# A change to a kernel

A Trainium2 kernel in Tile. Each change is traced through the code before it is run; then its result is given, and at the end why.

## The inputs

From the reference program:

~~~python
D_MODEL = 1024
BATCH = 1
SEQ = 1024
DEPTH = 1
CTX_LEN = 256
GRID_W = 64
D_MIX = D_MODEL
DN_HEAD_DIM = 128
DN_WIDTH = D_MIX // 2
DN_HEADS = DN_WIDTH // DN_HEAD_DIM
DN_CHUNK = 64
RG_WIDTH = D_MIX - DN_WIDTH
RG_BLOCKS = 8
RG_BLOCK_DIM = RG_WIDTH // RG_BLOCKS
RG_C = 8.0
CONV_K = 4
CONV_PAD_L = 2
N_GROUPS = 4
EXPERTS_PER_GROUP = 8
N_EXPERTS = N_GROUPS * EXPERTS_PER_GROUP
TOP_K = 2
D_EXPERT = D_MODEL // 4
DEEP_ALPHA = (2 * DEPTH) ** 0.25
DEEP_BETA = (8 * DEPTH) ** -0.25
LN_EPS = 1e-5
NORM_EPS = 1e-6
SPLITS = (3 * DN_WIDTH, 4 * DN_WIDTH, 4 * DN_WIDTH + 2 * DN_HEADS, 4 * DN_WIDTH + 4 * DN_HEADS,
          4 * DN_WIDTH + 4 * DN_HEADS + RG_WIDTH)
D_IN = 4 * DN_WIDTH + 4 * DN_HEADS + 2 * RG_WIDTH
kernel_name = "hybrid_deltanet_rglru_hmoe_dit"
_first_inputs = setup_inputs
_narrow_inputs = setup_inputs
~~~

The reference program's inputs, by name, type and shape:

~~~text
x: float32 [1, 1024, 1024]
c: float32 [1, 1024]
ctx: float32 [1, 256, 1024]
c_ctx: float32 [1024]
w_ada: float32 [1, 1024, 6144]
b_ada: float32 [1, 6144]
w_in: float32 [1, 1024, 3088]
conv_qkv_w: float32 [1, 4, 1536]
dn_a_log: float32 [1, 2, 4]
dn_dt_bias: float32 [1, 2, 4]
dn_onorm_w: float32 [1, 128]
rg_conv_w: float32 [1, 4, 512]
rg_conv_b: float32 [1, 512]
rg_wa: float32 [1, 2, 8, 64, 64]
rg_ba: float32 [1, 2, 512]
rg_wi: float32 [1, 2, 8, 64, 64]
rg_bi: float32 [1, 2, 512]
rg_lambda: float32 [1, 2, 512]
w_out: float32 [1, 1024, 1024]
ln_g: float32 [1, 2, 1024]
ln_b: float32 [1, 2, 1024]
router_wg: float32 [1, 1024, 4]
router_bg: float32 [1, 4]
router_we: float32 [1, 1024, 32]
router_be: float32 [1, 32]
w_e_gate: float32 [1, 32, 1024, 256]
w_e_up: float32 [1, 32, 1024, 256]
w_e_down: float32 [1, 32, 256, 1024]
~~~

## The kernel

This version passes the check below. Parts that the changes do not touch are left out, as marked.

~~~python
from contextlib import ExitStack
import numpy as np
import concourse.bass as bass
import concourse.tile as tile
from concourse import mybir
from concourse.masks import make_identity
from concourse._compat import with_exitstack
F32 = mybir.dt.float32
F32R = mybir.dt.float32r
I32 = mybir.dt.int32
AF = mybir.ActivationFunctionType
ALU = mybir.AluOpType
AX = mybir.AxisListType
PSUM = bass.MemoryType.PSUM
DRAM = bass.MemoryType.DRAM
P = 128
D = 1024
KT = D // P
NL = 1024
# ... lines 20 to 28 left out
def plan():
    blocks, runs = [], {}
    for b, pieces in enumerate(SHAPE):
# ... lines 32 to 42 left out
    for r in range(32):
        (base, s1), (base2, n2) = (runs[r] + [[runs[r][0][0] + runs[r][0][1], 0]])[:2]
        assert len(runs[r]) <= 2
        ranks.append((base, s1, base2 - s1 - base, s1 + n2))
    several = [b for b, p in enumerate(blocks) if len(p) > 1]
    assert several == list(range(several[0], len(blocks)))
    only = np.full((4, len(several), 128), 8192, dtype=np.float32)
    for j, b in enumerate(several):
        for i, (r, o, n) in enumerate(blocks[b]):
            only[i, j, o:o + n] = 0
    return blocks, ranks, several[0], np.ascontiguousarray(only.transpose(2, 0, 1).reshape(128, -1))
BLOCKS, RANKS, ONE, ONLY = plan()
NBLK = len(BLOCKS)
GROUPS = (0, 2), (2, 4), (6, 2)
PRI = 200
# ... lines 58 to 62 left out
XB, YH = 3, 12
WDVE, RY = (0, 1, 2, 3), 1
SQA, ORP, ZP, YLP = set(range(6, 8)), set(range(0, 8)), set(range(0, 8)), set(range(4, 8))
# ... lines 66 to 72 stand in the diff
         router_wg, router_bg, router_we, router_be, w_up, w_down, ranks, only, out):
    nc = tc.nc
    cst = ctx.enter_context(tc.tile_pool(name="cst", bufs=1))
    cas = ExitStack()
    ca = cas.enter_context(tc.tile_pool(name="ca", bufs=1))
    psx = [None, None, 0, 0]
    def psum_phase(nm, nj):
        if psx[0]:
            psx[0].close()
        psx[0] = ExitStack()
        psx[1] = psx[0].enter_context(tc.tile_pool(name=f"ps{nm}{nj}", bufs=1, space=PSUM, reuse_waits="tile"))
# ... lines 84 to 86 left out
    hp = hps.enter_context(tc.tile_pool(name="hp", bufs=1, side="right"))
    early = ExitStack()
    sb = early.enter_context(tc.tile_pool(name="early", bufs=1))
    def pm():
        return psx[1].tile([P, 512], F32, name="pm", tag="pm", bufs=psx[2])
# ... lines 92 to 94 left out
    def small(shape, name):
        return little[0].tile(shape, F32, name=name, tag=name, bufs=little[1])
    def rsqrt(o, v, n, add=0.0, kind=""):
# ... lines 98 to 112 left out
    half = cst.tile([P, 4], F32, name="half")
    nc.gpsimd.memset(half, -0.5)
    def rsqrt_pool(o, v, mul, add, kind=""):
# ... lines 116 to 122 left out
        nc.gpsimd.tensor_tensor(o, u, half[:, 0:n], op=ALU.pow)
# ... lines 124 to 127 left out
    def paired(t, t0, n):
        if t0 < 1024:
            v = t[:, 0:NL].rearrange("p (a r c) -> p a r c", r=4, c=64)
            return [v[:, :, 0:4:3, :] if t0 == 0 else v[:, ::-1, 2:0:-1, :]]
        v = t[:, NL:NT].rearrange("p (r c) -> p r c", c=64)
        return [v[:, 0:4:3, :], v[:, 2:0:-1, :]]
    ident = cst.tile([P, P], F32, name="ident")
    make_identity(nc, ident)
    sel32 = ca.tile([P, 32], F32, name="sel32")
    nc.vector.tensor_reduce(sel32, ident.rearrange("p (g r) -> p r g", r=32), axis=AX.X, op=ALU.add)
# ... lines 138 to 140 left out
    nc.sync.dma_start(cc[0:8, :], c[0].rearrange("(k p) -> k p", p=P))
    nc.sync.dma_start(cc[8:16, :], c_ctx.rearrange("(k p) -> k p", p=P))
    xt = {}
# ... lines 144 to 149 stand in the diff
    cT = ca.tile([P, KT, 32], F32, name="cT")
    nc.vector.memset(cT, 0.0)
    nc.vector.tensor_copy(cT[:, :, 0:2], p0[:, 0:16].rearrange("p (s k) -> p k s", s=2))
    w_ada_v = w_ada[0].rearrange("(k p) n -> p k n", p=P)
    ada = []
    def ada_rows(n):
        w = sb.tile([P, KT, 512], F32, name="wada", tag="wada", bufs=2)
        ada.append(nc.sync.dma_start(w, w_ada_v[:, :, n * 512:(n + 1) * 512]))
        if n == 0:
            for t in (8, 9):
                xt[t] = sb.tile([P, D], F32, name="xt", tag="xt", bufs=6)
                nc.sync.dma_start(xt[t], ctx_in[0, (t - 8) * P:(t - 7) * P, :])
        pr = pm()
        for k in range(KT):
            g = k % 4
            nc.tensor.matmul(pr[32 * g:32 * g + 32, :], cT[:, k, :], w[:, k, :], start=k < 4, stop=k >= 4)
        r = sb.tile([P, 512], F32, name="rows", tag="rows", bufs=2)
        nc.vector.tensor_copy(r, pr)
# ... lines 168 to 170 left out
    nc.tensor.transpose(p0[:, 16:64], br, ident[0:48, 0:48])
# ... lines 172 to 189 left out
    GT = (256, 512, 512)
    hhi = [hp.tile([P, KT, n], F32R, name=f"hhi{i}") for i, n in enumerate(GT)]
    hlo = [hp.tile([P, KT, n], F32R, name=f"hlo{i}") for i, n in enumerate(GT)]
# ... lines 193 to 197 left out
    for tiles in ((8, 9), (0, 1), (2, 3), (4, 5), (6, 7)):
        mv = sb.tile([P, 2, 2], F32, name="mv", tag="mv", bufs=3)
        for j in range(2):
            st = sb.tile([P, 2, 6], F32, name="st", tag="st", bufs=3)
# ... lines 202 to 218 left out
    for gi, (tiles, t0) in enumerate((((8, 9), 1024), ((0, 1, 2, 3), 0), ((4, 5, 6, 7), 512))):
# ... lines 220 to 223 left out
        for k in range(KT):
            pt = pm()
# ... lines 226 to 315 left out
    early.close()
    wps = ExitStack()
    wp = wps.enter_context(tc.tile_pool(name="wp", bufs=1, side="right"))
    main = ExitStack()
    sb = main.enter_context(tc.tile_pool(name="main", bufs=1))
    def g5(tag, n=NT, bufs=1):
        return sb.tile([P, n], F32, name=tag, tag=tag, bufs=bufs)
    w_in_v = w_in[0].rearrange("(k p) n -> p k n", p=P)
    unit = [0]
    def split_w(src, kk, n):
        raw = wp.tile([P, kk, n], F32, name="wraw", tag="wraw", bufs=PA["WRB"])
        s = nc.sync.dma_start(raw, src)
        if len(ada) < ADAN:
            ada.append(later(s, lastx if RAWX else ada[3]))
        hi = wp.tile([P, kk, n], F32R, name="whi", tag="whi", bufs=2)
        lo = wp.tile([P, kk, n], F32R, name="wlo", tag="wlo", bufs=2)
        i = unit[0]
        unit[0] += 1
        (nc.vector.tensor_copy if i in PA["HIV"] else nc.scalar.copy)(hi, raw)
        (nc.vector if i in PA["LOV"] else nc.gpsimd).tensor_tensor(lo, raw, hi.bitcast(F32), op=ALU.subtract)
        return hi, lo
# ... lines 337 to 349 stand in the diff
        pr = p.rearrange("p (r l) -> p r l", l=L)
        yr = yy.rearrange("p (r l) -> p r l", l=L)
        if bias is None:
            (nc.vector.tensor_scalar_mul if unit[0] in PA["C1V"] else nc.scalar.mul)(yr, pr, w(2))
        else:
            if unit[0] in PA["C1V"]:
                nc.vector.tensor_scalar(yr, pr, w(2), bias, op0=ALU.mult, op1=ALU.add)
            else:
                nc.scalar.activation(yr, pr, AF.Identity, bias=bias, scale=w(2))
        for j in (1, 0, 3):
            s = j - 2
            if s < 0:
                yo, xi = yr[:, :, -s:L], pr[:, :, 0:L + s]
            else:
                yo, xi = yr[:, :, 0:L - s], pr[:, :, s:L]
            nc.vector.scalar_tensor_tensor(yo, xi, w(j), yo, op0=ALU.mult, op1=ALU.add)
    def act_paired(dst, src, t0, n, func):
        d = paired(dst, t0, n)
        if t0 < 1024:
            nc.scalar.activation(d[0], src.rearrange("p (a b c) -> p a b c", b=2, c=64), func)
        else:
            for i in range(2):
                nc.scalar.activation(d[i], src[:, i * P:(i + 1) * P].rearrange("p (b c) -> p b c", c=64), func)
    dsc = ctx.enter_context(tc.tile_pool(name="dsc", bufs=1, space=DRAM))
# ... lines 374 to 395 left out
    done = set()
# ... lines 397 to 404 left out
        while name not in done:
            advance()
    tiles = {}
    def prep_a(h):
        kT = tiles[h, "k"]
        pss = pm()
        sq = g5("t5", bufs=2)
# ... lines 412 to 418 left out
        def tok(src, name):
            dst = g5("t5", bufs=2)
            for m0, m1 in ((0, 4), (4, 8), (8, 10)):
                pt = pm()
# ... lines 423 to 444 left out
        for d in range(2):
# ... lines 446 to 451 left out
            s_ = b if d else inu
# ... lines 453 to 475 left out
        if PA["PSS"]:
            pss = pm()
        sq = g5("t5", bufs=2)
# ... lines 479 to 505 left out
    def prep_b(h, At, bn0, inu):
# ... lines 507 to 542 left out
        ys = []
        for d in range(2):
            py = pm()
# ... lines 546 to 591 left out
    def ada_late():
        for n in range(8):
            pr = pj()
# ... lines 595 to 638 left out
        for gi, src in enumerate((rg_wa, rg_wi)):
# ... lines 640 to 689 left out
    def rg_out(j):
# ... lines 691 to 705 left out
        done.add(f"Y{j}")
        nc.sync.dma_start(yd[:, j, :], y)
    def z_gate(h):
        b_ = PA["ZB"][h]
        need(dict(q="A3", v="A3", a="B2", s="B3")[b_])
        zT = dict(q=lambda: g5("qT", NL), v=lambda: g5("vT")[:, 0:NL], a=lambda: g5("A", bufs=2)[:, 0:NL], s=lambda: g5("s4", NL, 2))[b_]()
# ... lines 712 to 715 left out
    side = ada_late()
    rest_ = [dict(x=rg, z=z_gate, g=rg_out)[c_[0]](int(c_[1])) for c_ in PA["ORD"].split()]
    nu_ = 0
    for w in [head(h) for h in range(4)] + rest_:
        for _ in w:
            nu_ += 1
            for _ in range(PA["ADV2"] if "B2" in done else PA["ADV1"]):
                advance()
            if nu_ > PA["A0"]:
                for _ in range(PA["PER"]):
# ... lines 726 to 731 stand in the diff
    cas.close()
    psx[0].close()
# ... lines 734 to 739 stand in the diff
    wo = ctx.enter_context(tc.tile_pool(name="wo", bufs=1, reuse_waits="tile"))
    fin = ExitStack()
    sb = fin.enter_context(tc.tile_pool(name="fin", bufs=1))
    def iota(name, w, pattern, base, cm, shape=None):
# ... lines 744 to 757 left out
    NONE = float(4 * NL)
    valw = rc.tile([P, 2, 2, 8], F32, name="valw")
    vi = rc.tile([P, 16], I32, name="vi")
    nc.gpsimd.iota(vi, pattern=[[0, 2], [-P, 8]], base=P * 7 - 4 * NL, channel_multiplier=1)
    nc.gpsimd.tensor_copy(valw[:, 0].rearrange("p k s -> p (k s)"), vi)
    rbias = rc.tile([P, 36], F32, name="rbias")
# ... lines 764 to 767 left out
    onl = rc.tile([P, 4, NBLK - ONE], F32, name="onl")
    nc.scalar.dma_start(onl, only.rearrange("p (i b) -> p i b", i=4))
    nc.gpsimd.tensor_scalar(onl, onl, NONE, None, op0=ALU.add)
    p1 = [ps.tile([P, 2, 2, P], F32, name=f"p1_{i}") for i in range(2)]
    p2 = ps.tile([P, 4, P], F32, name="p2")
    p3 = [ps.tile([P, 4, P], F32, name=f"p3_{d}") for d in range(2)]
    more = [ps, 0]
    def pf(use=None):
        if use == 2:
            return more[0].tile([P, 512], F32, name="pu", tag="pu", bufs=1 if more[0] is ps else 2)
        more[1] += 1
        i = more[1] % 2 if use is None else use
        return pfp.tile([P, 512], F32, name="pf", tag=f"pf{i}")
    def fetch(p, context=False):
        slot = 2 - p if context else p % 3
        w = 512 if context else 768
        t = sc.tile([P, 4, w], F32, name=f"st{slot}", tag=f"st{slot}")
        for h in range(4):
            nc.sync.dma_start(t[:, h, :], (spillc if context else spill)[h][:, p, :])
        return t
    def bcast(src, name):
# ... lines 789 to 799 stand in the diff
    def prepare():
        g1 = sb.tile([P, D], F32, name="g1", tag="h2", bufs=B_H2)
        nc.sync.dma_start(g1, md[:, 0:D].to_broadcast([P, D]))
        for i, k in enumerate((4, 5, 6, 7, 0, 1, 2, 3)):
            raw = sb.tile([P, D], F32, name="wor", tag="x1", bufs=XB)
            nc.sync.dma_start(raw, w_out[0, k * P:(k + 1) * P, :])
# ... lines 806 to 813 stand in the diff
        w["r"] = sb.tile([P, KT, 36], F32, name="wr")
        nc.sync.dma_start(w["r"][:, :, 0:4], router_wg[0].rearrange("(k p) g -> p k g", p=P))
        nc.sync.dma_start(w["r"][:, :, 4:36], router_we[0].rearrange("(k p) e -> p k e", p=P))
# ... lines 817 to 822 left out
        shb = sb.tile([P, KT, P], F32, name="shb", tag="hT", bufs=B_HT)
        nc.vector.tensor_copy(shb, mod2[:, 0, :, None].to_broadcast([P, KT, P]))
        yield 2
        pt = pf(2)
        for k in range(KT):
            nc.tensor.matmul(pt[:, 64:100], shb[:, k, :], w["r"][:, k, :], start=k == 0, stop=k == KT - 1)
        nc.vector.tensor_tensor(rbias, rbias, pt[:, 64:100], op=ALU.add)
        nc.vector.tensor_tensor(w["r"], w["r"], mod2[:, 1, :, None].to_broadcast([P, KT, 36]), op=ALU.mult)
    onw = cst.tile([P, 1], F32, name="onw")
# ... lines 832 to 843 stand in the diff
            nc.vector.scalar_tensor_tensor(x1[:, cs], x1[:, cs], a, pw, op0=ALU.mult, op1=ALU.add, **more_)
    def rest():
        for p in range(7, -1, -1):
            ts_ = slice(p * P, (p + 1) * P)
            yr = sb.tile([P, 4, P], F32, name="yr", tag="z", bufs=B_Z)
            nc.sync.dma_start(yr, yd[:, :, ts_])
            x1 = sb.tile([P, D], F32, name="x1", tag="x1", bufs=XB)
            for b in range(2):
                c0 = 64 * (p if (p + b) % 2 == 0 else 15 - p)
                nc.sync.dma_start(x1[64 * b:64 * b + 64, :], x[0, c0:c0 + 64, :])
            yh = sb.tile([P, 4, P], F32R, name="yh", tag="yh", bufs=B_Y)
            yl = sb.tile([P, 4, P], F32R, name="yl", tag="yl", bufs=B_Y)
            nc.scalar.copy(yh, yr)
            nc.gpsimd.tensor_tensor(yl, yr, yh.bitcast(F32), op=ALU.subtract)
            yield 2
            yield from project(yh, yl, 1, x1, ALPHA)
            nc.scalar.dma_start(xd[ts_, :], x1)
            yield RY
    def finish(p):
        ts_ = slice(p * P, (p + 1) * P)
        yh = sb.tile([P, 4, P], F32R, name="yh", tag="yh", bufs=B_Y)
        yl = sb.tile([P, 4, P], F32R, name="yl", tag="yl", bufs=B_Y)
        z = sb.tile([P, 4, P], F32, name="z", tag="z", bufs=B_Z)
        nc.sync.dma_start(z, zd[:, :, ts_])
        x1 = sb.tile([P, D], F32, name="x1", tag="x1", bufs=XB)
        nc.sync.dma_start(x1, xd[ts_, :])
        o = o_[p]
        sq = sb.tile([P, 4, P], F32, name="sq", tag="sq", bufs=B_SQ)
# ... lines 872 to 875 left out
        else:
            nc.scalar.activation(sq, o, AF.Square)
            nc.vector.tensor_reduce(ms, sq, axis=AX.X, op=ALU.add)
# ... lines 879 to 881 left out
        pt = pf(1)
        for h in range(4):
            nc.tensor.transpose(pt[:, h * P:(h + 1) * P], o[:, h, :], ident)
        if p in ZP:
            nc.scalar.activation(sq, pt.rearrange("p (h f) -> p h f", f=P), AF.Identity, scale=onw)
            nc.gpsimd.tensor_tensor(z, z, sq, op=ALU.mult)
        else:
            nc.vector.scalar_tensor_tensor(z, pt.rearrange("p (h f) -> p h f", f=P), onw, z, op0=ALU.mult, op1=ALU.mult)
        nc.scalar.copy(yh, z)
        (nc.gpsimd if p in YLP else nc.vector).tensor_tensor(yl, z, yh.bitcast(F32), op=ALU.subtract)
        yield 2
        sums = small([P, 3], "sums")
        yield from project(yh, yl, 0, x1, 1.0, sums)
        h2 = sb.tile([P, D], F32, name="h2", tag="h2", bufs=B_H2)
        nm = small([P, 1], "nmx")
        nc.gpsimd.tensor_scalar(nm, sums[:, 0:1], sums[:, 1:2], -1.0 / D, op0=ALU.add, op1=ALU.mult)
# ... lines 898 to 905 stand in the diff
        rs = stds(x1, nm, h2, ALPHA * ALPHA * LN_EPS, "h")
        nb = small([P, 1], "nb2")
        nc.gpsimd.tensor_tensor(nb, nm, rs, op=ALU.mult)
        nc.scalar.activation(h2, x1, AF.Identity, bias=nb, scale=rs)
        nc.scalar.dma_start(h2d[ts_, :], h2)
        normed.add(p)
        yield YH
        hT = sb.tile([P, KT, P], F32, name="hT", tag="hT", bufs=B_HT)
        for b in range(2):
            pt = pf(2)
            for k in range(4):
                nc.tensor.transpose(pt[:, k * P:(k + 1) * P], h2[:, (4 * b + k) * P:(4 * b + k + 1) * P], ident)
            nc.scalar.copy(hT[:, 4 * b:4 * b + 4, :], pt.rearrange("p (k f) -> p k f", f=P))
            yield 1
        pr = pf(2)
        for k in range(KT):
# ... lines 922 to 928 stand in the diff
        nc.scalar.activation(t, v, AF.Square, bias=nm, accum_out=var)
        rsqrt_pool(rs, var, 1.0 / D, eps, kind)
        return rs
# ... lines 932 to 939 stand in the diff
                    with tc.high_priority(a[2]):
                        a[1] = clock[0] + (next(a[0]) or 1)
                except StopIteration:
                    active.remove(a)
    S = [None] * 4
    st = {}
    for q in ((1, 0), (1, 1), (0, 0), (0, 1), (0, 2)):
        st[q] = fetch(q[1], q[0])
        if q == (1, 1):
            start(prepare())
            tick()
    def scan_step(step):
        first, last = step == 0, step == 19
        lat = step >= 4
        t = step - 4 if lat else step
# ... lines 955 to 957 left out
        s_ = st[not lat, p]
        hf = [slice(64 * ((t + d) % 2), 64 * ((t + d) % 2) + 64) for d in range(2)]
        ab = t % 2
        part = lambda h, name, c0, n=64: s_[:, h, OFF[name] + c0:OFF[name] + c0 + n]
# ... lines 962 to 989 left out
        for i, hh in enumerate(pairs):
# ... lines 991 to 996 left out
            if lat:
                for j, h in enumerate(hh):
                    nc.scalar.mul(vn[:, h, :], p1[i][:, j, 1, :], scol[:, h, 0, ab, m:m + 1])
            yield
        if not last:
            for i, hh in enumerate(pairs):
# ... lines 1003 to 1015 left out
        if lat:
            for i, hh in enumerate(pairs):
                for j, h in enumerate(hh):
                    for d in range(2):
# ... lines 1020 to 1041 stand in the diff
        return rt.tile(shape, dt, name=name, tag=name, bufs=bufs)
    O = T_([P, 2, 8, 4, 8], "O")
    Of = O.rearrange("p k m g e -> p k m (g e)")
    OO = T_([P, 8, 32], "OO")
    pos = T_([P, 8, 32], "pos")
    load = T_([P, 32], "load")
    first, places = [], []
# ... lines 1049 to 1055 stand in the diff
        V.tensor_reduce(mx, v, axis=AX.X, op=ALU.max)
        k = T_([P, nt, n], name + "k")
        V.tensor_tensor(k, v, mx[:, :, None].to_broadcast([P, nt, n]), op=ALU.is_ge)
        V.tensor_tensor(k, k, down8[:, None, 0:n].to_broadcast([P, nt, n]), op=ALU.mult)
        km = T_([P, nt], name + "km")
        V.tensor_reduce(km, k, axis=AX.X, op=ALU.max)
        V.tensor_tensor(k, k, km[:, :, None].to_broadcast([P, nt, n]), op=ALU.is_equal)
        return k, mx
    def choose(s0, n):
        ss = slice(s0, s0 + n)
        G, E4 = lgt[:, 256 + 4 * s0:256 + 4 * (s0 + n)].rearrange("p (m g) -> p m g", g=4), lgt[:, 32 * s0:32 * (s0 + n)].rearrange("p (m e) -> p m e", e=8)
        o1_, m1_ = first_max(E4, 8, 4 * n, "a")
        og, gmx = first_max(G, 4, n, "g")
        yield
        e2 = T_([P, 4 * n, 8], "e2")
        V.scalar_tensor_tensor(e2, o1_, -1e30, E4, op0=ALU.mult, op1=ALU.add)
        o2_, m2_ = first_max(e2, 8, 4 * n, "b")
        yield
        for k, o in enumerate((o1_, o2_)):
            V.tensor_tensor(O[:, k, ss], og[:, :, :, None].to_broadcast([P, n, 4, 8]), o.rearrange("p (m g) e -> p m g e", g=4), op=ALU.mult)
        V.tensor_tensor(OO[:, ss], Of[:, 0, ss], Of[:, 1, ss], op=ALU.add)
        dg = T_([P, n, 4], "dg")
        V.tensor_tensor(dg, G, gmx[:, :, None].to_broadcast([P, n, 4]), op=ALU.subtract)
        nc.scalar.activation(dg, dg, AF.Exp)
        ex = T_([P, n, 4], "ex")
        e1 = T_([P, n], "e1")
        V.tensor_tensor(ex, m2_.rearrange("p (m g) -> p m g", g=4), m1_.rearrange("p (m g) -> p m g", g=4), op=ALU.subtract)
        V.tensor_tensor(ex, ex, og, op=ALU.mult)
        V.tensor_reduce(e1, ex, axis=AX.X, op=ALU.add)
        nc.scalar.activation(e1, e1, AF.Exp)
        yield
        pg = T_([P, n], "pg")
        V.tensor_reduce(pg, dg, axis=AX.X, op=ALU.add)
        V.scalar_tensor_tensor(pg, e1, 1.0, pg, op0=ALU.add, op1=ALU.mult)
# ... lines 1090 to 1095 stand in the diff
        kcol = T_([32, 1], "kcol")
        kd_ = T_([32, 32], "kd_")
# ... lines 1098 to 1114 stand in the diff
    def split(slot, n, name, s0, T_=T_, ge=None):
        ge = T_([P, 2, n, 32], name + "ge") if ge is None else ge
        sk, ski, hii = T_([P, 2, n], name + "sk"), T_([P, 2, n], name + "ski", I32), T_([P, 2, n], name + "hii", I32)
        slo, shi = T_([P, 2, n], name + "slo"), T_([P, 2, n], name + "shi")
        V.tensor_tensor(ge, slot[:, None].to_broadcast([P, 2, n, 32]), Of[:, :, s0:s0 + n], op=ALU.mult)
        V.tensor_reduce(sk, ge, axis=AX.X, op=ALU.add)
        V.tensor_copy(ski, sk)
        V.tensor_scalar(hii, ski, 7, None, op0=ALU.arith_shift_right)
        V.tensor_copy(shi, hii)
        V.tensor_scalar(ski, ski, 127, None, op0=ALU.bitwise_and)
        V.tensor_copy(slo, ski)
        return slo, shi
    def slots(s0, n):
        slot, ge = T_([P, n, 32], "slot"), T_([P, n, 32], "sge")
        p_ = pos[:, s0:s0 + n]
        V.tensor_tensor(ge, p_, bc(kv[:, 1, :], n), op=ALU.is_ge)
        V.tensor_tensor(slot, p_, bc(kv[:, 0, :], n), op=ALU.add)
        V.tensor_tensor(ge, ge, bc(kv[:, 2, :], n), op=ALU.mult)
        V.tensor_tensor(slot, slot, ge, op=ALU.add)
        V.tensor_tensor(ge, p_, bc(kv[:, 3, :], n), op=ALU.is_ge)
# ... lines 1135 to 1141 stand in the diff
        for k in range(2):
            V.tensor_tensor(alo[:, k], io128[:, None, :].to_broadcast([P, n, P]), slo[:, k, :, None].to_broadcast([P, n, P]), op=ALU.is_equal)
        for j in range(2):
            V.tensor_tensor(bv[:, :, :, j, :], bh, valw[:, j, :, s0:s0 + n, None].to_broadcast([P, 2, n, NBLK]), op=ALU.mult)
        return alo, bv
    def table(alo, bv, n, o, start, stop):
        m = 2 * bv.shape[-1]
        for k in range(2):
            for s in range(n):
# ... lines 1151 to 1181 stand in the diff
        pc = before(s0, n)
        yield
# ... lines 1184 to 1216 stand in the diff
    for i, b in enumerate(ORDER):
# ... lines 1218 to 1250 stand in the diff
    for a in xgs:
        nc.gpsimd.memset(a, 0.0)
    route_last()
    ri, wslot = rows_of(ptab, NBLK, "tb")
    rows_to = T_([P, 4, NBLK - ONE], "rows_to", I32)
    V.tensor_tensor(rows_to, ptab[:, None, ONE:NBLK].to_broadcast([P, 4, NBLK - ONE]), onl, op=ALU.add)
    def parts(pieces):
        if len(pieces) == 1:
            return pieces
        k = 64 if all(o % 64 == 0 and n % 64 == 0 for _, o, n in pieces) else 32
        return [(r, i, k) for r, o, n in pieces for i in range(o, o + n, k)]
    class Block:
        def __init__(self, b, pieces, cols, to, weights):
            self.xg, self.pieces, self.cols, self.to, self.weights = xgs[b % 3], pieces, cols, to, weights
            self.used = max(o + n for _, o, n in pieces)
        def gather(self):
            return nc.gpsimd.indirect_dma_start(out=self.xg, out_offset=None, in_=h2d, in_offset=bass.IndirectOffsetOnAxis(ap=self.cols, axis=0),
                                         bounds_check=NL - 1, oob_is_err=False)
        def transpose(self):
            u = self.used
            self.xT = sb.tile([P, KT, P], F32, name="xT", tag="xT", bufs=2)
            for q in range(2):
                pt = pf()
                for k in range(4):
                    nc.tensor.transpose(pt[:, k * P:k * P + u], self.xg[0:u, (4 * q + k) * P:(4 * q + k + 1) * P], ident[0:u, 0:u])
                for k in range(4):
                    i = 4 * q + k
                    if k < 2:
                        nc.scalar.activation(self.xT[:, i, 0:u], pt[:, k * P:k * P + u], AF.Identity, bias=mod2[:, 0, i:i + 1], scale=mod2[:, 1, i:i + 1])
                    else:
                        nc.vector.tensor_scalar(self.xT[:, i, 0:u], pt[:, k * P:k * P + u], mod2[:, 1, i:i + 1], mod2[:, 0, i:i + 1], op0=ALU.mult, op1=ALU.add)
        def up(self, ws):
            u = self.used
# ... lines 1284 to 1290 stand in the diff
        def turn(self):
            u = self.used
            pt = pf()
            for f in range(2):
                nc.tensor.transpose(pt[:, f * P:f * P + u], self.hid[0:u, f * P:(f + 1) * P], ident[0:u, 0:u])
            self.hT = sb.tile([P, 2, P], F32, name="hT", tag="hT", bufs=2)
# ... lines 1297 to 1316 stand in the diff
            b = ORDER[i]
            to = [rows_to[:, j, b - ONE:b - ONE + 1] for j in range(4)] if b >= ONE else [ri[:, b:b + 1]]
            blocks.append(Block(i, BLOCKS[b], ri[:, b:b + 1], to, wslot[:, b:b + 1]))
            blocks[i].got = blocks[i].gather()
    for i in range(3):
        make(i)
    ahead(-1, -1, after=blocks[2].got)
    blocks[0].transpose()
    for i in range(NBLK + 1):
        if i < NBLK:
            blocks[i].up(W)
            ahead(i, i - 2)
        if i > 0:
            blocks[i - 1].down(Wd)
            ahead(min(i, NBLK - 1), i - 1)
        if i + 1 < NBLK:
            blocks[i + 1].transpose()
            make(i + 3)
        if i < NBLK:
            blocks[i].turn()
    osm = sb.tile([P, D], F32, name="osm", tag="xg1")
    used = [0]
    def O_(shape, name, dt=F32):
# ... lines 1340 to 1347 left out
    V.tensor_scalar(ov, ov, 0.0, 127.0, op0=ALU.max, op1=ALU.add)
    V.tensor_copy(ovi, ov)
    V.tensor_scalar(ovi, ovi, 7, None, op0=ALU.arith_shift_right)
# ... lines 1351 to 1354 left out
    V.tensor_tensor(ov, oin, ov, op=ALU.subtract)
# ... lines 1356 to 1360 left out
    V.tensor_tensor(oslot, pos, bc(ov, 8), op=ALU.add)
    V.scalar_tensor_tensor(oslot, oge, BIG, oslot, op0=ALU.mult, op1=ALU.add)
# ... lines 1363 to 1366 left out
    with tc.For_i(0, nov, 1):
        jn = O_([P, 1], "jn")
        V.tensor_scalar_add(jn, jb, float(NBLK))
        bv = O_([P, 2, 8, 2], "obv")
# ... lines 1371 to 1373 left out
        pt = psm.tile([P, 512], F32, name="ptab", tag="ptab")
        for k in range(2):
            alo = sb.tile([P, 8, P], F32, name="xT", tag="xT", bufs=2)
            V.tensor_tensor(alo, io128[:, None, :].to_broadcast([P, 8, P]), oslo[:, k, :, None].to_broadcast([P, 8, P]), op=ALU.is_equal)
            for s in range(8):
                nc.tensor.matmul(pt[:, 0:2], alo[:, s, :], bv[:, k, s, :], start=k == s == 0, stop=k == 1 and s == 7)
        ori, ow = rows_of(pt, 1, "ob")
# ... lines 1381 to 1383 left out
        V.tensor_reduce(ef, le, axis=AX.X, op=ALU.add)
        ei = O_([1, 1], "ei", I32)
        V.tensor_copy(ei, ef)
        V.tensor_scalar_add(jb, jb, 1.0)
        e = nc.sync.value_load(ei[0:1, 0:1], min_val=0, max_val=31)
# ... lines 1389 to 1409 stand in the diff
        ts, two = (t0, t0 + 1), slice(t0, t0 + 2)
# ... lines 1411 to 1417 stand in the diff
                nc.vector.tensor_scalar_mul(var, var, 1.0 / D)
                nc.vector.tensor_scalar_mul(mean, nm, -1.0)
            else:
# ... lines 1421 to 1424 left out
        for t in ts:
            nc.vector.scalar_tensor_tensor(xs[t], xs[t], mv[:, t, 0:1], lg1, op0=ALU.subtract, op1=ALU.mult)
# ... lines 1427 to 1430 left out
        for t in ts:
            x_ = xs[t]
# ... lines 1433 to 1447 left out
_OUTS = [((1, 1024, 1024), 'float32')]
def kernel(**inputs):
# ... lines 1450 to 1456 left out
    for name, a in {**{n: inputs[n] for n in _INS}, **packed, **_CONSTS}.items():
        a = np.ascontiguousarray(a)
        arrays[f"in_{name}_dram"] = a
        args.append(nc.dram_tensor(f"in_{name}_dram", a.shape, _mybir.dt.from_np(a.dtype), kind="ExternalInput").ap())
    for i, (shape, dtype) in enumerate(_OUTS):
        dt = _mybir.dt.from_np(np.dtype(dtype))
        args.append(nc.dram_tensor(f"out_{i}_dram", shape, dt, kind="ExternalOutput").ap())
# ... lines 1464 to 1466 left out
    got = tuple(r.results[0][f"out_{i}_dram"] for i in range(len(_OUTS)))
    return got[0]
~~~

## The check

Each version is built for the chip and then run in the instruction-level simulator with its race detector on. The run must end, and the outputs must be finite and agree with the reference within bounds. A version can fail by a data race, a semaphore race, a deadlock, NaN or inf, wrong values, a read of memory that it has not written, or a refusal by the build. The simulator fills memory that was never written with NaN and refuses most reads of bytes that still belong to an earlier tile. Tile gives a tile its slot at its first write; tiles of one tag take their slots in the order in which the code first writes them, while other ready work may be reordered; a deadlock over slots is found when the kernel is built. The race detector takes semaphore waits and drains, with what follows from them, as order. Queue order serves between TensorE's matmuls and transposes, except in the row-tile case below; on another engine it does not order a compute instruction's write after an earlier compute instruction's read, whatever the distance. It also counts as data races, when nothing orders them, two engines on one PSUM bank and 32-partition quadrant, reads included; two matmuls from different row tiles of one tiling mode into one bank and quadrant; and two Pool instructions in which different Q7 cores both read or both write the same 16 partitions, the cores being counted from each operand's start partition. A wait on an engine's compute instruction covers its earlier compute instructions. Most reads of SBUF or PSUM bytes last written under another tensor's name are refused, padding included.

## Change 1, to the kernel above

~~~diff
--- before.py
+++ after.py
@@ -66,7 +66,7 @@
 YB = 3
 DEPTH = 2
 PA = {'ORD': 'x0 z1 x1 g0 z2 z0 x2 x3 g1 g2 g3 z3', 'ZB': 'qvsa', 'ADV1': 1, 'ADV2': 2, 'PER': 1, 'A0': 0, 'SQB': 1, 'GELU': 0, 'GSTG': 1, 'PM': (4, 4), 'HIV': (3, 8, 10, 14, 17, 20, 23), 'LOV': (2, 4, 21), 'C1V': (0, 1, 3, 4, 5, 14, 15, 19, 23), 'PSS': 0, 'TOK': (('kt', 4), ('v', 4)), 'EMV': 0, 'RGV': 0, 'CVB': 3, 'WRB': 3, 'HO': 'kvq', 'SQP': 0, 'YMA': 0}
-RING = 6, 6
+UNITS = 18
 @with_exitstack
 def hybrid_block(ctx, tc, x, c, ctx_in, c_ctx, w_ada, b_ada, w_in, conv_qkv_w, dn_a_log, dn_dt_bias, dn_onorm_w,
          rg_conv_w, rg_conv_b, rg_wa, rg_ba, rg_wi, rg_bi, rg_lambda, w_out, ln_g, ln_b,
@@ -144,6 +144,9 @@
     def later(s, after):
         tc.add_manual_dep(s.ins, after.ins.name, mybir.DependencyInfo(mybir.DependencyClass.Sync, mybir.DependencyReason.SCHED_ONLY), reason="needed sooner")
         return s
+    def fill(n, after, bank):
+        for _ in range(n):
+            later(nc.tensor.matmul(bank[:, 0:P], ident, ident, start=True, stop=True), after)
     nc.scalar.activation(cc, cc, AF.Silu)
     p0 = pm()
     nc.tensor.transpose(p0[:, 0:16], cc, ident[0:16, 0:16])
@@ -337,13 +340,14 @@
     def mm3(o, lh, ll, rh, rl, start, stop):
         nc.tensor.matmul(o, lh, rh, start=start, stop=False)
         nc.tensor.matmul(o, lh, rl, start=False, stop=False)
-        nc.tensor.matmul(o, ll, rh, start=False, stop=stop)
+        return nc.tensor.matmul(o, ll, rh, start=False, stop=stop)
+    end = []
     def proj_cm(col, ctx_too):
         hi, lo = split_w(w_in_v[:, :, col:col + P], KT, P)
         for gi, t0, n in ((0, 1024, 256), (1, 0, 512), (2, 512, 512))[0 if ctx_too else 1:]:
             p = pj()
             for k in range(KT):
-                mm3(p[:, :n], hi[:, k, :], lo[:, k, :], hhi[gi][:, k, :], hlo[gi][:, k, :], k == 0, k == KT - 1)
+                end[:] = [mm3(p[:, :n], hi[:, k, :], lo[:, k, :], hhi[gi][:, k, :], hlo[gi][:, k, :], k == 0, k == KT - 1)]
             yield p[:, :n], t0, n
     def conv(yy, p, t0, w, bias):
         L = 64 if t0 < 1024 else 256
@@ -726,6 +730,7 @@
                     next(side, None)
     for _ in side:
         pass
+    fill(24, end[0], pm())
     main.close()
     wps.close()
     hps.close()
@@ -734,6 +739,7 @@
     ALPHA = 2.0 ** 0.25
     pfp = ctx.enter_context(tc.tile_pool(name="pf", bufs=1, space=PSUM, reuse_waits="tile"))
     rc = ctx.enter_context(tc.tile_pool(name="rc", bufs=1))
+    rt = ctx.enter_context(tc.tile_pool(name="rt", bufs=1, side="right", reuse_waits="tile"))
     scs, pss = ExitStack(), ExitStack()
     sc = scs.enter_context(tc.tile_pool(name="scan", bufs=1, side="right"))
     ps = pss.enter_context(tc.tile_pool(name="pscan", bufs=1, space=PSUM, reuse_waits="tile"))
@@ -789,11 +795,11 @@
         t = sb.tile([P, D], F32, name=name)
         nc.sync.dma_start(t, src.to_broadcast([P, D]))
         return t
-    whi = [wo.tile([P, KT, 512], F32R, name=f"whi{n}", tag=f"w{2 + n}") for n in range(2)]
-    wlo = [[wo.tile([P, 4, 512], F32R, name=f"wlo{n}{q}", tag=f"d{2 + 2 * n + q}") for q in range(2)] for n in range(2)]
+    whi = [[wo.tile([P, 4, 512], F32R, name=f"whi{n}{q}", tag=f"u{n if q else 10 + n}") for q in range(2)] for n in range(2)]
+    wlo = [[wo.tile([P, 4, 512], F32R, name=f"wlo{n}{q}", tag=f"u{2 + n if q else 12 + n}") for q in range(2)] for n in range(2)]
     lgt = rc.tile([P, 288], F32, name="lgt")
     h2d = dsc.tile([NL, D], F32, name="h2d", tag="h2d")
-    acc = [dsc.tile([NL, 512], F32, name=f"acc{q}", tag=f"acc{q}") for q in range(2)]
+    acc = dsc.tile([NL, D], F32, name="acc", tag="acc")
     xd = dsc.tile([NL, D], F32, name="xd", tag="xd")
     mod2 = rc.tile([P, 2, KT], F32, name="mod2")
     w = {}
@@ -806,8 +812,8 @@
             (nc.vector if i in WDVE else nc.gpsimd).tensor_tensor(raw, raw, g1, op=ALU.mult)
             for n in range(2):
                 cs = slice(n * 512, (n + 1) * 512)
-                nc.scalar.copy(whi[n][:, k, :], raw[:, cs])
-                nc.gpsimd.tensor_tensor(wlo[n][k // 4][:, k % 4, :], raw[:, cs], whi[n][:, k, :].bitcast(F32), op=ALU.subtract)
+                nc.scalar.copy(whi[n][k // 4][:, k % 4, :], raw[:, cs])
+                nc.gpsimd.tensor_tensor(wlo[n][k // 4][:, k % 4, :], raw[:, cs], whi[n][k // 4][:, k % 4, :].bitcast(F32), op=ALU.subtract)
             if i == 3:
                 start(rest())
             yield 3 if i < 4 else 8
@@ -832,12 +838,13 @@
     nc.sync.dma_start(onw, dn_onorm_w[0].rearrange("(p o) -> p o", o=1))
     o_ = {}
     normed, through = set(), set()
+    seen = []
     def project(yh, yl, half, x1, a, sums=None):
         for n in range(2):
             cs = slice(n * 512, (n + 1) * 512)
             pw = pf(n if half else 0)
             for k in range(4):
-                mm3(pw, yh[:, k, :], yl[:, k, :], whi[n][:, 4 * half + k, :], wlo[n][half][:, k, :], k == 0, k == 3)
+                end[:] = [mm3(pw, yh[:, k, :], yl[:, k, :], whi[n][half][:, k, :], wlo[n][half][:, k, :], k == 0, k == 3)]
                 if k % 2:
                     yield 1
             more_ = dict(accum_out=sums[:, n:n + 1]) if sums is not None else {}
@@ -898,8 +905,7 @@
         rs = stds(x1, nm, h2, LN_EPS, "x")
         nc.vector.scalar_tensor_tensor(x1, x1, nm, w["lg"], op0=ALU.add, op1=ALU.mult)
         nc.vector.scalar_tensor_tensor(x1, x1, rs, w["lb"], op0=ALU.mult, op1=ALU.add, accum_out=sums[:, 2:3])
-        for q in range(2):
-            nc.scalar.dma_start(acc[q][ts_, :], x1[:, q * 512:(q + 1) * 512])
+        nc.scalar.dma_start(acc[ts_, :], x1)
         yield 2
         nm = small([P, 1], "nmh")
         nc.gpsimd.tensor_scalar(nm, sums[:, 2:3], -1.0 / D, None, op0=ALU.mult)
@@ -922,7 +928,7 @@
             nc.tensor.matmul(pr[:, 0:36], hT[:, k, :], w["r"][:, k, :], start=k == 0, stop=k == KT - 1)
         s_ = 7 - p
         nc.vector.tensor_tensor(lgt[:, 32 * s_:32 * s_ + 32], pr[:, 4:36], rbias[:, 4:36], op=ALU.add)
-        nc.vector.tensor_tensor(lgt[:, 256 + 4 * s_:260 + 4 * s_], pr[:, 0:4], rbias[:, 0:4], op=ALU.add)
+        seen[:] = [nc.vector.tensor_tensor(lgt[:, 256 + 4 * s_:260 + 4 * s_], pr[:, 0:4], rbias[:, 0:4], op=ALU.add)]
         through.add(p)
     def stds(v, nm, t, eps, kind):
         var, rs = small([P, 1], "var" + kind), small([P, 1], "rs2" + kind)
@@ -932,8 +938,13 @@
     active, clock = [], [0]
     def start(g, before=0):
         active.append([g, clock[0], before])
+    routes = []
     def tick():
         clock[0] += 1
+        for r in list(routes):
+            if r[0] in through and (r[1] is ps or more[0] is not ps):
+                routes.remove(r)
+                start(r[2]())
         for a in list(active):
             if a[1] <= clock[0]:
                 try:
@@ -1020,22 +1031,6 @@
                         nc.tensor.matmul(p2[hf[d], h, :], part(h, "p", 64 * d)[hf[d]], vn[hf[d], h, :], start=True, stop=True)
                 nc.vector.tensor_tensor(o_[p][:, 2 * i:2 * i + 2, :], p2[:, 2 * i:2 * i + 2, :], o_[p][:, 2 * i:2 * i + 2, :], op=ALU.add)
                 yield
-    for step in range(20):
-        t = step - 4
-        for _ in scan_step(step):
-            tick()
-        if 1 <= t <= 5:
-            st[0, t + 2] = fetch(t + 2)
-        elif 8 <= t <= 12:
-            st[0, 12 - t] = fetch(12 - t)
-        if t >= 8:
-            start(finish(15 - t), PRI if t >= 14 else 0)
-    scs.close()
-    pss.close()
-    psm = ctx.enter_context(tc.tile_pool(name="psm", bufs=1, space=PSUM, reuse_waits="tile"))
-    rt = ctx.enter_context(tc.tile_pool(name="rt", bufs=1, side="right", reuse_waits="tile"))
-    me = ctx.enter_context(tc.tile_pool(name="me", bufs=1, side="right", reuse_waits="tile"))
-    more[0] = psm
     V = nc.vector
     BIG = float(1 << 20)
     def T_(shape, name, dt=F32, bufs=1):
@@ -1049,7 +1044,6 @@
     nE = T_([P, 32], "nE")
     kv = T_([P, 4, 32], "kv")
     permi = T_([1, 32], "permi", I32)
-    ptab = psm.tile([P, 512], F32, name="ptab", tag="ptab")
     bc = lambda a, n: a[:, None, :].to_broadcast([P, n, 32])
     def first_max(v, n, nt, name):
         mx = T_([P, nt], name + "mx")
@@ -1090,6 +1084,8 @@
         V.reciprocal(pg, pg)
         V.tensor_copy(valw[:, 1, 0, ss], pg)
         V.tensor_tensor(valw[:, 1, 1, ss], pg, e1, op=ALU.mult)
+    def bank():
+        return pf(2) if more[0] is ps else psm.tile([P, 512], F32, name="py", tag="py", bufs=3)
     def rank(load):
         key = T_([P, 32], "key")
         V.scalar_tensor_tensor(key, load, 32.0, iodn, op0=ALU.mult, op1=ALU.add)
@@ -1098,17 +1094,15 @@
         V.tensor_tensor(kd_, key[0:32, :], ident[0:32, 0:32], op=ALU.mult)
         V.tensor_reduce(kcol, kd_, axis=AX.X, op=ALU.add)
         V.tensor_scalar(kd_, key[0:32, :], kcol, None, op0=ALU.is_lt)
-        pk = psm.tile([P, 512], F32, name="py", tag="py", bufs=3)
+        pk = bank()
         nc.tensor.matmul(pk[:, 0:32], on128[0:32, :], kd_, start=True, stop=True)
-        yield
         rt_ = T_([32, 32], "rt_")
         V.tensor_scalar(rt_, pk[0:32, 0:32], iocol[0:32, :], None, op0=ALU.is_equal)
         re = T_([32, 32], "re")
         V.transpose(re, rt_)
         nc.tensor.matmul(pk[0:1, 256:288], iocol[0:32, :], re, start=True, stop=True)
         V.tensor_copy(permi, pk[0:1, 256:288])
-        yield
-        krt = T_([32, 4, 32], "krt")
+        krt = T_([P, 4, 32], "bk")[0:32]
         V.tensor_tensor(krt, rt_[:, None, :].to_broadcast([32, 4, 32]), kr[:, :, None].to_broadcast([32, 4, 32]), op=ALU.mult)
         nc.tensor.matmul(pk[:, 64:192], on128[0:32, :], krt, start=True, stop=True)
         V.tensor_copy(kv, pk[:, 64:192].rearrange("p (i e) -> p i e", e=32))
@@ -1135,7 +1129,7 @@
         V.scalar_tensor_tensor(slot, ge, BIG, slot, op0=ALU.mult, op1=ALU.add)
         slo, shi = split(slot, n, "m", s0)
         if not places:
-            places.append(wo.tile([P, 2, 8, P], F32, name="places", tag="d5"))
+            places.append(wo.tile([P, 2, 8, P], F32, name="places", tag="u13"))
         alo = places[0][:, :, s0:s0 + n, :]
         bh, bv = T_([P, 2, n, NBLK], "bh"), T_([P, 2, n, 2, NBLK], "bv")
         V.tensor_tensor(bh, io128[:, None, None, 0:NBLK].to_broadcast([P, 2, n, NBLK]), shi[:, :, :, None].to_broadcast([P, 2, n, NBLK]), op=ALU.is_equal)
@@ -1151,31 +1145,34 @@
                 nc.tensor.matmul(o[:, 0:m], alo[:, k, s, :], bv[:, k, s], start=start and k == s == 0, stop=stop and k == 1 and s == n - 1)
     def rows_of(pt, n, name):
         ri, w = T_([P, n], name + "ri", I32), T_([P, n], name + "w")
-        V.tensor_scalar(ri, pt[:, 0:n], NONE, None, op0=ALU.add)
+        got = V.tensor_scalar(ri, pt[:, 0:n], NONE, None, op0=ALU.add)
         V.tensor_copy(w, pt[:, n:2 * n])
+        if n == NBLK:
+            fill(26, got, psm.tile([P, 512], F32, name="py", tag="py", bufs=3))
         return ri, w
     def before(s0, n):
         Z = T_([P, n + 1, 32], "Z")
         V.memset(Z[:, 0, :], 0.0)
         for m in range(n):
             V.tensor_tensor(Z[:, m + 1, :], Z[:, m, :], OO[:, s0 + m], op=ALU.add)
-        pc = psm.tile([P, 512], F32, name="py", tag="py", bufs=3)
+        pc = bank()
         nc.tensor.matmul(pc[:, 0:32 * n + 32], on128, Z, start=True, stop=False)
         nc.tensor.matmul(pc[:, 0:32 * n], lts, OO[:, s0:s0 + n], start=False, stop=True)
         return pc
     def counted(s0, n, pc):
         V.tensor_tensor(pos[:, s0:s0 + n, :], pc[:, 0:32 * n].rearrange("p (m e) -> p m e", e=32), bc(load, n), op=ALU.add)
-        V.tensor_tensor(nE if s0 + n == 8 else load, pc[:, 32 * n:32 * n + 32], load, op=ALU.add)
+        return V.tensor_tensor(nE if s0 + n == 8 else load, pc[:, 32 * n:32 * n + 32], load, op=ALU.add)
     def route_first():
         s0, n = GROUPS[0]
-        yield from choose(s0, n)
-        pc = before(s0, n)
-        yield
+        for _ in choose(s0, n):
+            yield
         with tc.high_priority(300):
+            pc = before(s0, n)
             V.tensor_copy(load, pc[:, 32 * n:32 * n + 32])
-            yield from rank(load)
-        V.tensor_copy(pos[:, 0:n, :], pc[:, 0:32 * n].rearrange("p (m e) -> p m e", e=32))
-        ahead(-1, -1, 2)
+            V.tensor_copy(pos[:, 0:n, :], pc[:, 0:32 * n].rearrange("p (m e) -> p m e", e=32))
+            rank(load)
+        known.append(True)
+        ahead(-1, -1)
     def route_mid():
         s0, n = GROUPS[1]
         yield from choose(s0, n)
@@ -1184,33 +1181,39 @@
         counted(s0, n, pc)
         while 0 not in normed:
             yield
+        fill(10, end[0], psm.tile([P, 512], F32, name="py", tag="py", bufs=3))
         for s0, n in GROUPS[0:2]:
             table(*slots(s0, n), n, ptab, s0 == 0, False)
             yield
     def route_last():
         s0, n = GROUPS[2]
+        fill(18, seen[0], psm.tile([P, 512], F32, name="py", tag="py", bufs=3))
         for _ in choose(s0, n):
             pass
-        counted(s0, n, before(s0, n))
+        got = counted(s0, n, before(s0, n))
+        fill(14, got, psm.tile([P, 512], F32, name="py", tag="py", bufs=3))
         table(*slots(s0, n), n, ptab, False, True)
-    sb_moe = []
-    def place(tag, shape, i, last):
-        pool = me if i < 2 else wo if i <= last else sb_moe[0]
-        return pool.tile(shape, F32, name=f"{tag}{i}", tag=f"{tag}{i}")
+    sb_moe = {}
+    known = []
+    def pool_of(i):
+        return wo if i < 4 or 10 <= i < 14 and "me" in sb_moe else sb_moe.get("me") if i < 10 else sb_moe.get("moe") if i >= 14 else None
+    def place(i, shape):
+        return pool_of(i).tile(shape, F32, name=f"u{i}", tag=f"u{i}")
     loads = []
     def behind(s, after):
         for o in ([after] if after is not None else []) + loads[-DEPTH:][:1] * (len(loads) >= DEPTH):
             tc.add_manual_dep(s.ins, o.ins.name, mybir.DependencyInfo(mybir.DependencyClass.Sync, mybir.DependencyReason.SCHED_ONLY), reason="needed sooner")
         loads.append(s)
-    def load_w(e, i, after=None):
-        w = place("w", [P, KT, 512], i, 3)
-        sl = bass.ds(e, 1)
-        src = w_up[sl].rearrange("o p (k f) -> p (o k) f", k=KT)
-        for q in range(2):
-            behind(nc.sync.dma_start(w[:, 4 * q:4 * q + 4, :], src[:, 4 * q:4 * q + 4, :]), None if q else after)
-        return w
-    def load_d(e, i, after=None):
-        w = place("d", [P, 2, D], i, 5)
+    def load_w(e, places, after=None):
+        ws = []
+        src = w_up[bass.ds(e, 1)].rearrange("o p (k f) -> p (o k) f", k=KT)
+        for q, i in enumerate(places):
+            w = place(i, [P, 4, 512])
+            behind(nc.sync.dma_start(w, src[:, 4 * q:4 * q + 4, :]), None if q else after)
+            ws.append(w)
+        return ws
+    def load_d(e, places, after=None):
+        w = place(places[0], [P, 2, D])
         behind(nc.sync.dma_start(w, w_down[bass.ds(e, 1)].rearrange("o p (k f) -> p (o k) f", k=2)), after)
         return w
     uses = {}
@@ -1218,33 +1221,52 @@
         for r, _, _ in BLOCKS[b]:
             uses.setdefault(r, []).append(i)
     regs, W, Wd = {}, {}, {}
-    free = [list(range(n)) for n in RING]
+    free = list(range(UNITS))
     held = [{}, {}]
-    def ahead(done, done_d, most=32, after=None):
-        for h, f, k in zip(held, free, (done, done_d)):
+    def ahead(done, done_d, after=None):
+        for h, k in zip(held, (done, done_d)):
             for r in sorted(h, key=lambda r: uses[r][-1]):
                 if uses[r][-1] <= k:
-                    f.append(h.pop(r))
-        for r in list(uses)[:most]:
-            for ws, h, f, load, last in ((W, held[0], free[0], load_w, 3), (Wd, held[1], free[1], load_d, 5)):
-                if r not in ws and f and (sb_moe or f[0] <= last):
+                    free.extend(h.pop(r))
+        if not known:
+            return
+        for r in uses:
+            for ws, h, load, n in ((W, held[0], load_w, 2), (Wd, held[1], load_d, 1)):
+                if r not in ws:
+                    if len(free) < n or any(pool_of(i) is None for i in free[:n]):
+                        return
                     if r not in regs:
                         regs[r] = nc.sync.value_load(permi[0:1, r:r + 1], min_val=0, max_val=31)
-                    h[r] = f.pop(0)
+                    h[r] = free[:n]
+                    del free[:n]
                     ws[r] = load(regs[r], h[r], after)
-    parts_ = [route_first, route_mid]
-    while active:
-        for (s0, n), go in zip(GROUPS, list(parts_)):
-            if go and 8 - s0 - n in through:
-                parts_[GROUPS.index((s0, n))] = None
-                start(go())
+    routes[:] = [(8 - sum(GROUPS[0]), ps, route_first), (8 - sum(GROUPS[1]), None, route_mid)]
+    for step in range(20):
+        t = step - 4
+        for _ in scan_step(step):
+            tick()
+        if 1 <= t <= 5:
+            st[0, t + 2] = fetch(t + 2)
+        elif 8 <= t <= 12:
+            st[0, 12 - t] = fetch(12 - t)
+        if t >= 8:
+            start(finish(15 - t), PRI if t >= 14 else 0)
+    scs.close()
+    pss.close()
+    psm = ctx.enter_context(tc.tile_pool(name="psm", bufs=1, space=PSUM, reuse_waits="tile"))
+    me = ctx.enter_context(tc.tile_pool(name="me", bufs=1, side="right", reuse_waits="tile"))
+    more[0] = psm
+    ptab = psm.tile([P, 512], F32, name="ptab", tag="ptab")
+    sb_moe["me"] = me
+    ahead(-1, -1)
+    while active or routes:
         tick()
     fin.close()
     more[0] = None
     little[:] = cst, 2
     sb = ctx.enter_context(tc.tile_pool(name="moe", bufs=1, reuse_waits="tile"))
-    sb_moe.append(sb)
-    ahead(-1, -1, 4)
+    sb_moe["moe"] = sb
+    ahead(-1, -1)
     gt2 = sb.tile([P, D], F32, name="gt2", tag="gt2")
     nc.scalar.dma_start(gt2, md[:, 3072:4096].to_broadcast([P, D]))
     xgs = [sb.tile([P, D], F32, name=f"xg{i}", tag=f"xg{i}") for i in range(3)]
@@ -1284,7 +1306,7 @@
             pu = psm.tile([P, 512], F32, name="pu", tag="pu", bufs=2)
             for k in range(KT):
                 for r, o, n in parts(self.pieces):
-                    nc.tensor.matmul(pu[o:o + n, :], self.xT[:, k, o:o + n], ws[r][:, k, :], start=k == 0, stop=k == KT - 1)
+                    nc.tensor.matmul(pu[o:o + n, :], self.xT[:, k, o:o + n], ws[r][k // 4][:, k % 4, :], start=k == 0, stop=k == KT - 1)
             self.hid = sb.tile([P, 256], F32, name="hid", tag="hid", bufs=2)
             nc.scalar.activation(self.hid[0:u], pu[0:u, 0:256], AF.Silu)
             nc.vector.tensor_tensor(self.hid[0:u], self.hid[0:u], pu[0:u, 256:512], op=ALU.mult)
@@ -1297,20 +1319,17 @@
             nc.scalar.copy(self.hT[:, :, 0:u], pt[:, 0:256].rearrange("p (f t) -> p f t", t=P)[:, :, 0:u])
         def down(self, ws):
             u = self.used
-            ys = []
+            y = sb.tile([P, D], F32, name="y", tag="y", bufs=YB)
             for q in range(2):
-                y = sb.tile([P, 512], F32, name="y", tag="y", bufs=2 * YB)
-                ys.append(y)
                 qs = slice(q * 512, (q + 1) * 512)
                 py = psm.tile([P, 512], F32, name="py", tag="py", bufs=3)
                 for f in range(2):
                     for r, o, n in parts(self.pieces):
                         nc.tensor.matmul(py[o:o + n, :], self.hT[:, f, o:o + n], ws[r][:, f, qs], start=f == 0, stop=f == 1)
-                nc.vector.scalar_tensor_tensor(y[0:u], py[0:u, :], self.weights[0:u], gt2[0:u, qs], op0=ALU.mult, op1=ALU.mult)
+                nc.vector.scalar_tensor_tensor(y[0:u, qs], py[0:u, :], self.weights[0:u], gt2[0:u, qs], op0=ALU.mult, op1=ALU.mult)
             for (r, o, n), to in zip(self.pieces, self.to):
-                for q, y in enumerate(ys):
-                    nc.gpsimd.indirect_dma_start(out=acc[q], out_offset=bass.IndirectOffsetOnAxis(ap=to[0:o + n], axis=0), in_=y[0:o + n], in_offset=None,
-                                                 bounds_check=NL - 1, oob_is_err=False, compute_op=ALU.add)
+                nc.gpsimd.indirect_dma_start(out=acc, out_offset=bass.IndirectOffsetOnAxis(ap=to[0:o + n], axis=0), in_=y[0:o + n], in_offset=None,
+                                             bounds_check=NL - 1, oob_is_err=False, compute_op=ALU.add)
     blocks = []
     def make(i):
         if i < NBLK:
@@ -1389,21 +1408,20 @@
         one = Block(0, [(0, 0, P)], ori, [ori], ow)
         one.gather()
         one.transpose()
-        one.up([load_w(e, 0)])
+        one.up([load_w(e, (0, 1))])
         one.turn()
-        one.down([load_d(e, 0)])
-    gb = place("w", [P, 2, D], 2, 3)
+        one.down([load_d(e, (2,))])
+    gb = place(3, [P, 2, D])
     lg1, lb1 = gb[:, 0, :], gb[:, 1, :]
     nc.sync.dma_start(lg1, ln_g[0, 1:2, :].to_broadcast([P, D]))
     nc.sync.dma_start(lb1, ln_b[0, 1:2, :].to_broadcast([P, D]))
     xs = []
     for i in range(4):
-        x2 = place("d", [P, 2, D], 1 + i, 5)
+        x2 = place(4 + i, [P, 2, D])
         for q in range(2):
             t = 2 * i + q
             xs.append(x2[:, q, :])
-            for h in range(2):
-                nc.sync.dma_start(xs[t][:, h * 512:(h + 1) * 512], acc[h][t * P:(t + 1) * P, :])
+            nc.sync.dma_start(xs[t], acc[t * P:(t + 1) * P, :])
     mv = cst.tile([P, 8, 2], F32, name="mv3")
     rs = cst.tile([P, 8], F32, name="rs3")
     for t0 in range(0, 8, 2):
@@ -1411,7 +1429,7 @@
         for t in ts:
             x_, mean, var = xs[t], mv[:, t, 0:1], mv[:, t, 1:2]
             if t in (3, 5, 6, 7):
-                sq = sb.tile([P, D], F32, name="sq2", tag="xT", bufs=2)
+                sq = sb.tile([P, D], F32, name="sq2", tag="y", bufs=YB)
                 nm = small([P, 1], "nm3")
                 nc.scalar.activation(sq, x_, AF.Identity, scale=-1.0 / D, accum_out=nm)
                 nc.scalar.activation(sq, x_, AF.Square, bias=nm, accum_out=var)
~~~

### Trace

1. The diff, hunk by hunk.
 - `RING = 6, 6` becomes `UNITS = 18`: one list of 8 KiB weight units.
 - New `fill`: throwaway fp32 matmuls of `ident` into a PSUM bank, each behind a given instruction.
 - `mm3` returns its last matmul, and `end` keeps it. 24 fills go into a `pm()` tile before `main.close()`.
 - `rt` (right side) is opened before `sc` instead of after it closes.
 - `whi` is cut into halves; `whi`/`wlo` take tags u0 to u3 (half 1) and u10 to u13 (half 0) in `wo`.
 - `acc` becomes one `[NL, D]` DRAM tile, and scatter and loads are joined.
 - `seen` keeps the `lgt` add; `routes` lets `tick` start routing.
 - The scan loop moves below the routing functions; `ptab` and `me` open after it.
 - `bank()` picks `pf(2)` or `py`; `krt` takes tag `bk`; `rank` loses its yields.
 - `places` moves from tag `d5` to `u13`.
 - `rows_of`, `route_mid` and `route_last` gain fills.
 - `place`, `load_w`, `load_d` and `ahead` are rewritten over units; `most` is removed.
 - `up`, `down`, the overflow loop and the final loads follow; `sq2` takes tag `y`.

2. Fills. `fill(24, end[0], pm())` writes 128 columns of one pm tile; all writes are TensorE, full 128 rows, one row tile. `ident` is in `cst`, written long before. `end` is set by every `proj_cm`, so `end[0]` exists. For `route_mid`, `end[0]` is a `project` matmul, set by `rest()`/`finish`. Nothing reads the banks afterwards. The operands are legal: fp32 from SBUF into PSUM. This closes.

3. Half-split of the output weights. `prepare` writes `whi[n][k // 4][:, k % 4, :]`; `project` reads `whi[n][half][:, k, :]`. For k = 5, half 1, index 1, against index 4*1+1 = 5 before: same data. `wlo[n][half]` is unchanged in meaning. u0 to u3 serve half 1, used by `rest()`; u10 to u13 serve half 0, used by `finish` down to p = 0. Sizes are 4*512*4 = 8 KiB for each. In `wo` eight units make 64 KiB, as two 16 KiB plus four 8 KiB did. Closed.

4. `acc`. Rows of 1024 floats are written by `finish`, accumulated by one indirect DMA of `y[0:o + n]`, and read as whole rows. `y` is `[P, D]` with `YB` buffers, equal bytes to 2*YB halves. Overlapping scatters to one tensor are ordered by Tile through `acc`. `sq2` under `y` has the same shape. Closed.

5. `krt = T_([P, 4, 32], "bk")[0:32]`. Tag `bk` also holds `first_max`'s `k` for name "b", `[P, 8, 8]` at n = 2 and `[P, 16, 8]` at n = 4, 512 bytes at most, equal to 4*32*4. The o2_ tile has its last read in the `O` writes of `choose`, before `rank` in code. No cycle there; closed.

6. The unit list, by hand. `ahead` returns unless `known` is set, which `route_first` does after `rank`. It starts once 6 is in `through`, with `r[1] is ps`, so possibly during the scan. With no "me", `pool_of(0..3)` is `wo` and `pool_of(4)` is `sb_moe.get("me")`, None. First run: up weights take [0, 1], down takes [2]. Second: `free[:2]` = [3, 4]; 4 gives None, so `ahead` returns. The loads wait for half-1 weights' release after `rest()`. Fine so far.

7. After the scan, `sb_moe["me"] = me` and `ahead(-1, -1)`. Now `pool_of` gives `me` for 4 to 9 and `wo` for 10 to 13. The walk: run 2 up [3, 4], down [5]; run 3 up [6, 7], down [8]; run 4 up [9, 10], down [11]; run 5 up [12, 13]; its down [14] needs "moe", which is None, so return. There are 32 runs (`for r in range(32)` in `plan`), so a fifth exists. The old `most` limit of 2 no longer stops this walk. If `known` were set only after `me` opened, `route_first`'s own `ahead(-1, -1)` would make the same walk from unit 0.

8. Does that meet `places`? Its line is `wo.tile([P, 2, 8, P], F32, name="places", tag="u13")`, the same pool and tag as unit 13, with one buffer. It is created and first written in `slots`, called by `route_mid` and `route_last`. `route_mid` is registered with None, so it starts only when `more[0] is not ps`. That assignment stands before `ahead(-1, -1)` in straight code with no `tick()` between; the first tick with psm is in `while active or routes:`. So where `known` was already set, the u13 load precedes `places`.

9. The late case of step 7: could `route_mid` reach `slots` before `route_first` sets `known`? `route_first` needs tile 6 through, while `route_mid` needs tile 2, and then waits for `0 in normed`. `choose` yields three times in each, so `route_first` ends first. In both cases the order of first writes on u13 is: `wlo[1][0]`, the fifth run's upper weight half, then `places`.

10. Follow the slot. Tiles of one tag take it in code order, so `places` waits for release of the weight tile on u13. That tile's readers are the matmuls `ws[r][k // 4][:, k % 4, :]` in `Block.up`. They need `self.xT`, from `self.xg`, from `gather` with `ri[:, b:b + 1]`. `ri` is written by `rows_of(ptab, NBLK, "tb")`, and `ptab` by `table`, whose stationary operand `alo` is a slice of `places[0]`. Its write `V.tensor_tensor(alo[:, k], ...)` needs the slot. The chain closes on itself: weights on u13 wait for blocks, blocks for `ptab`, `ptab` for `places`, `places` for u13.

11. Can reordering avoid it? Other ready work may move, but the order of first writes on one tag does not. Every group goes through the same `places[0]`, so no row table is complete without it. In the version before, `places` sat on `d5`, and ring position 5 was not reached before `route_last`, because `most` was 2 and then 4 there. The suspicion is not closed by any printed line.

12. Space, briefly. `rt` now lives beside the scan tiles; its sum depends on omitted tile shapes and cannot be formed. `me` holds 4 to 9, 48 KiB, as two 16 KiB and two 8 KiB tiles did; `moe` holds 14 to 17. A build refusal for space is possible, but no line shows it.

13. Other places. `bank()` uses `pf(2)` while `ps` is open, in the same bank rotation as `prepare` and `finish`; within `rank`, PE writes and DVE reads of one tile are ordered by Tile. The overflow loop's `(0, 1)` and `(2,)`, and the final units 3 to 7, come after all blocks. No fault there.

14. Ranking: the cycle on u13 holds on every schedule and is found while slots are allotted, at build. A space refusal is only a possibility. The forecast is a deadlock over the slot that `places` shares with unit 13.

Verdict before the run: it deadlocks (chance of passing: 6 in 100).

### Result

The version deadlocked.

~~~text
DeadlockException: Deadlock detected!
Tile mslo_7676 (needed by I-7684, InstTensorCopy from kernel.py::1119) is waiting for a slot of tag 'mslo' (without tag= or offset=, a tile's tag is its name) of pool 'rt' (bufs=1); all of that tag's slots are held by mslo_7643.
Tile bv_7686 (needed by I-7690, InstTensorTensor from kernel.py::1139) is waiting for a slot of tag 'bv' (without tag= or offset=, a tile's tag is its name) of pool 'rt' (bufs=1); all of that tag's slots are held by bv_7654.
Tile places_7652 (needed by I-7656, InstTensorTensor from kernel.py::1137) is waiting for a slot of tag 'u13' of pool 'wo' (bufs=1); all of that tag's slots are held by u13_7405.
Tile osm_9801 (needed by I-9837, InstMemset from kernel.py::1385) is waiting for a slot of tag 'xg1' of pool 'moe' (bufs=1); all of that tag's slots are held by xg1_7772.
Tile osp_9812 (needed by I-9813, InstTensorTensor from kernel.py::1379) is waiting for a slot of tag 'xg2' of pool 'moe' (bufs=1); all of that tag's slots are held by xg2_7773.
Tile mski_7874 (needed by I-7880, InstTensorCopy from kernel.py::1115) is waiting for a slot of tag 'mski' (without tag= or offset=, a tile's tag is its name) of pool 'rt' (bufs=1); all of that tag's slots are held by mski_7674.
Tile u0_8002 (needed by I-8003, InstDMACopy from kernel.py::1212) is waiting for a slot of tag 'u0' (without tag= or offset=, a tile's tag is its name) of pool 'wo' (bufs=1); all of that tag's slots are held by u0_6801.
If the tiles on a line above must be live at the same time, raise bufs= for their tag or give some of them another tag.
  line 1482, in kernel: with _tile.TileContext(nc, schedule_with_timeline_sim=True) as tc:
~~~

## Trying a fix

Step 10 found it: `places_7652`, needed by I-7656, waits for `u13` of `wo`, held by `u13_7405`, the unit-13 weight load. The repair can put the first write of `places` before that load; `pool_of` can withhold unit 13 until `places` exists.

~~~diff
--- before.py
+++ after.py
@@ -1197,5 +1197,5 @@
     known = []
     def pool_of(i):
-        return wo if i < 4 or 10 <= i < 14 and "me" in sb_moe else sb_moe.get("me") if i < 10 else sb_moe.get("moe") if i >= 14 else None
+        return wo if i < 4 or 10 <= i < 14 and "me" in sb_moe and (i < 13 or places) else sb_moe.get("me") if i < 10 else sb_moe.get("moe") if i >= 14 else None
     def place(i, shape):
         return pool_of(i).tile(shape, F32, name=f"u{i}", tag=f"u{i}")
~~~

The walk now stops at [12, 13] until `route_mid` has written `places`. The `ahead` after `moe` opens then loads unit 13, which waits for the table matmuls of `route_last`; those need no routed weights. No space is added. Every second later load queues behind it through `behind`, without a cycle. The remaining risk is a race or wrong value among the fills, joined scatters or `bk`, which the build failure hid. Chance of passing: 80 in 100.

The patched version passed the check.

The run confirms that `places` and unit 13 can share `u13` once `places` is written first; the patched version was not run on a chip. The patch cures the fault for the check. It gives up prefetch: the fifth run's upper halves are not loaded before `moe` opens, and unit 13 then follows the last use of `places`. The pass does not test the fills, the joined scatters or `bk` one by one.

## Why change 1 failed

The deciding rule comes from the checker's text: tiles of one tag are first written in code order, whatever else is reordered. A prefetched weight may therefore precede `places` on a one-buffer tag only if its release does not depend on `places`. Before the change `places` sat on `d5`, and the `most` limits of 2 and 4 kept position 5 untouched until after `route_last`.

On a chip. The build stops while the instructions are being ordered, so no program exists and nothing reaches a chip.

The trace in hindsight. Steps 7 to 10 decided it, and they hold: the dealing of units up to [12, 13], the straight code before the next `tick()`, and the loop back to `places`. The message does not state whether `known` was set before `me` opened; step 9 covers both cases.

Step 12 left space open because tile shapes are omitted. The patched version shows that the space is enough: it leaves the early `rt` pool and the tags and sizes of all units as they were. It also passes with step 4's joined `acc` and step 5's `krt` on `bk` unchanged.

To carry over. When a shared list of slots replaces separate rings and a limit on prefetch goes, deal the slots by hand up to the stop condition. Check that no prefetched tile takes the last free slot of a tag whose later tile is needed before any use of that prefetch can run, since the slot is released only after all its uses.
